# A change to a kernel

A Trainium2 kernel in raw Bass. Each change is traced through the code before it is run; then its result is given, and at the end why.

## The inputs

From the reference program:

~~~python
D_MODEL = 1024
BATCH = 1
SEQ = 1024
DEPTH = 1
EXPAND = 2
D_INNER = EXPAND * D_MODEL
D_CONV = D_INNER // 2
D_RET = D_INNER - D_CONV
RET_HEADS = 4
RET_QK_DIM = 256
RET_V_DIM = D_RET // RET_HEADS
CONV_WIDTH = 31
CHUNK = 128
ROPE_BASE = 10000.0
NORM_EPS = 1e-6
N_IN = 3 * D_CONV + 2 * RET_HEADS * RET_QK_DIM + 2 * D_RET
_first_inputs = first_inputs
_narrow_inputs = first_inputs
CHUNK_2 = 64
D_MIX = D_MODEL
HEAD_DIM = 64
GROUP_W = D_MIX // 4
A_GROUPS = GROUP_W // HEAD_DIM
A_BLOCK = 128
B_HEADS = GROUP_W // HEAD_DIM
B_PREV_CHUNKS = 8
B_BAND = (B_PREV_CHUNKS + 1) * CHUNK_2
REL_CLIP = 128
C_HEADS = GROUP_W // HEAD_DIM
IDX_HEADS = 8
IDX_DIM = 64
TOPK_MAX = 256
Q_BLOCK = 128
T5_BUCKETS = 32
T5_MAX_DIST = 128
N_MEM = 256
M_HEADS = GROUP_W // HEAD_DIM
DEEPNORM_ALPHA = (2 * DEPTH) ** 0.25
DEEPNORM_BETA = (8 * DEPTH) ** -0.25
LN_EPS = 1e-5
D_IN = sum(SPLITS)
_first_inputs_2 = second_inputs
_narrow_inputs_2 = second_inputs
CHUNK_3 = 64
D_FF = 2816
def setup_inputs(seed=0):
    out = dict(first_inputs(seed))
    for name, value in second_inputs(seed + 1).items():
        if name != "x":
            out[name + "_2"] = value
    for name, value in third_inputs(seed + 2).items():
        if name != "x":
            out[name + "_3"] = value
    return out
def setup_inputs(seed=0):
    import zlib
    import numpy as np
    out = dict(_drawn_inputs(seed))
    spreads = {}
    factors = {}
    for name, (base, spread) in spreads.items():
        noise = np.random.default_rng([zlib.crc32(name.encode()), seed]).standard_normal(out[name].shape)
        drawn = base * np.exp(spread * noise) if base else spread * noise
        out[name] = __import__('jax').numpy.asarray(drawn.astype(out[name].dtype))
    for name, factor in factors.items():
        out[name] = (out[name] * factor).astype(out[name].dtype)
    return out
~~~

## The kernel

This version passes the check below. Parts that the changes do not touch are left out, as marked.

~~~python
from contextlib import ExitStack
import numpy as np
import concourse.bass as bass
from concourse import mybir
F32 = mybir.dt.float32
F32R = mybir.dt.float32r
I32 = mybir.dt.int32
ACT = mybir.ActivationFunctionType
ALU = mybir.AluOpType
AXX = mybir.AxisListType.X
P = 128
S = 1024
D = 1024
KT = D // P
TT = S // P
HALF = 512
# ... lines 17 to 25 left out
D_FF = 2816
FT = D_FF // P
# ... lines 28 to 42 left out
class Count:
    def __init__(self, eng, sem):
        self.eng, self.sem, self.n = eng, sem, 0
    def then(self, ins):
        self.n += 1
        ins.then_inc(self.sem, 1)
        self.eng.wait_ge(self.sem, self.n)
    def mark(self, ins):
        self.n += 1
        ins.then_inc(self.sem, 1)
    def settle(self):
        self.eng.wait_ge(self.sem, self.n)
def bcast(ap, offset, n, reps=P):
    return bass.AP(ap.tensor, offset, [[0, reps], [1, n]])
def build(nc, a, out):
    top = ExitStack()
    held = []
    def sem(name):
        held.append(nc.alloc_semaphore(name))
        return held[-1]
# ... lines 63 to 66 left out
    def at(kb, name, shape, dt=F32):
        size = 4 * int(np.prod(shape[1:]))
        assert kb * 1024 + size <= 206 * 1024, (name, kb, size)
        return nc.alloc_sbuf_tensor_at(name, shape, dt, offset=17 * 1024 + int(kb * 1024))
    with top:
# ... lines 72 to 76 left out
        eps5 = at(4.125, "eps5", [P, 1])
        ones_col = at(4.1875, "ones_col", [P, 1])
        wt = at(5, "wt", [P, 2, KT, P])
        pair = [top.enter_context(nc.psum_tensor(f"pair{i}", [P, 2, HALF], F32)) for i in range(4)]
# ... lines 81 to 83 left out
        def flat(pr):
            return pr[:, :, :].rearrange("p a b -> p (a b)")
# ... lines 86 to 115 left out
        with nc.Block() as block:
            @block.sync
            def _(sp):
                sp.dma_start(cols[:], a["cols"]).then_inc(consts_in, 16)
                sp.dma_start(ident[:], a["ident"]).then_inc(consts_in, 16)
                sp.dma_start(adab[:], bcast(a["ada_b"], 0, 3 * D)).then_inc(consts_in, 16)
                for k in range(KT):
                    if k >= 3:
                        sp.wait_ge(ada_used, k - 2)
                    sp.dma_start(ada[:, k % 3, :], a["ada_w"][k * P:(k + 1) * P, :]).then_inc(ada_in[k % 3], 16)
                first_tiles(sp, a["w_conv"], 0, glu_w)
            @block.scalar
            def _(act):
                act.dma_start(x_sb[:], a["x"].rearrange("(t p) d -> p t d", p=P)).then_inc(x_in, 16)
                act.wait_ge(consts_in, 48)
                nc.scalar.activation(cact[:], col("c"), ACT.Silu).then_inc(cact_done, 1)
                act.wait_ge(x_in, 16)
                for t in range(TT):
                    if t:
                        act.wait_ge(ss_done, t)
                    nc.scalar.activation(junk[:], x_sb[:, t, :], ACT.Square,
                                         accum_out=ss[:, t:t + 1]).then_inc(ss_done, 1)
                act.wait_ge(ss_done, TT)
                act.wait_ge(eps_set, 1)
                nc.scalar.activation(rstd[:], ss[:], ACT.Sqrt, bias=eps6[:], scale=1.0 / D).then_inc(std_done, 1)
                act.wait_ge(diag_done, 1)
                for k in range(KT):
                    act.wait_ge(xt_done, k + 1)
                    if k >= 2:
                        act.wait_ge(u_lo_ok, k - 1)
                    nc.scalar.activation(u_raw[:, k % 2, :], flat(pair[(3 + k) % 4]), ACT.Identity,
                                         bias=msum[:, k:k + 1], scale=g1[:, k:k + 1]).then_inc(xt_free, 1)
            @block.vector
            def _(dve):
                chain = Count(dve, dve1)
# ... lines 151 to 184 left out
            def _(pe):
                for k in range(KT):
                    pe.wait_ge(cb_done, KT)
                    pe.wait_ge(ada_in[k % 3], 16 * (k // 3 + 1))
                    for n in range(6):
                        last = nc.tensor.matmul(pair[n // 2][:, n % 2, :], cb[:, k, :],
                                                ada[:, k % 3, n * HALF:(n + 1) * HALF],
                                                start=(k == 0), stop=(k == KT - 1))
                    if k < KT - 1:
                        last.then_inc(ada_used, 1)
                last.then_inc(mod_done, 1)
                pe.wait_ge(xn_done, TT)
                pe.wait_ge(consts_in, 48)
                for k in range(KT):
                    if k == 1:
                        pe.wait_ge(diag_done, 1)
                    if k >= 4:
                        pe.wait_ge(xt_free, k - 3)
                    for t in range(TT):
                        last = nc.tensor.transpose(pair[(3 + k) % 4][:, t // 4, (t % 4) * P:(t % 4 + 1) * P],
                                                   x_sb[:, t, k * P:(k + 1) * P], ident[:])
                    last.then_inc(xt_done, 1)
# ... lines 207 to 224 left out
        def split_tiles(pool, parts, n, ready, hi_ok, split, used, base):
            w_hi, w_lo = parts
# ... lines 227 to 236 left out
        def products(bank, w, x, k, n_k, first=True, last=True):
# ... lines 238 to 422 left out
        def first_vector(dve):
# ... lines 424 to 458 left out
            def deviation():
                dve.wait_ge(std_ok, 1)
                nc.vector.reciprocal(inv[:], inv[:]).then_inc(inv_ok, 1)
# ... lines 462 to 703 left out
        def ret_vector(dve):
            chain = Count(dve, ret_dve)
# ... lines 706 to 769 left out
        def project_out(tag, lhs, w_tile, w_order, w_loads, res_src, xt, tmp, small, g_bc, b_bc, g_src, b_src, dst,
# ... lines 771 to 802 left out
            def run_tensor(pe, tail=()):
# ... lines 804 to 811 left out
                def product(n, k, t, h):
                    bank = pair[t % 2][:, h, :]
# ... lines 814 to 881 left out
            def run_vector(dve):
                chain = Count(dve, own)
# ... lines 884 to 976 left out
        def out_sync(sp):
# ... lines 978 to 981 left out
            def residual(t):
                sp.dma_start(xo[t % 3][:], a["x"][t * P:(t + 1) * P, :]).then_inc(res_in[t % 3], 16)
            def store(t):
                sp.wait_ge(h_ok, t + 1)
                sp.dma_start(h2[t * P:(t + 1) * P, :], xo[t % 3][:]).then_inc(h2_out[t % 3], 16)
# ... lines 987 to 1114 left out
        def out_vector(dve):
            def add(j, t):
# ... lines 1117 to 1301 left out
        def mix_tensor(pe):
            def row_projection(step, n):
                c0, c1 = row_columns(n)
                pe.wait_ge(row_lo, step + 1)
                for t in range(TT):
# ... lines 1307 to 1309 left out
                    bank = row_bank(j)[:, 0:c1 - c0]
# ... lines 1311 to 1442 left out
        def mix_vector(dve):
            chain = Count(dve, a_own)
            ROWS_AT = [2, 4, 5, 6, 7, 9, 10, 11]
            def row_low(step, n):
                dve.wait_ge(row_hi, step + 1)
                nc.vector.tensor_tensor(w_row[n][2][:], w_row[n][1][:], w_row[n][0][:].bitcast(F32),
                                        ALU.subtract).then_inc(row_lo, 1)
            def row_evacuation(step, t):
# ... lines 1451 to 1453 left out
                nc.vector.tensor_tensor(row2[:, t, c0:c1], row_bank(j)[:, 0:c1 - c0], b_row[:, c0:c1],
                                        ALU.add).then_inc(row_ok, 1)
# ... lines 1456 to 1469 left out
            def gate_norm():
# ... lines 1471 to 1473 left out
                for t in range(TT):
                    nc.vector.scalar_tensor_tensor(row2[:, t, 0:MEM], row2[:, t, 0:MEM], rva[:, t:t + 1], a_b_bc[:],
                                                   ALU.mult, ALU.add).then_inc(a_v_ok, 1)
            def gate_product(c):
# ... lines 1478 to 1480 left out
                nc.vector.tensor_tensor(u, flat(pair[c]), u, ALU.mult).then_inc(a_mul, 1)
# ... lines 1482 to 1502 left out
            for n, (t, g) in enumerate(logits):
# ... lines 1504 to 1509 left out
                else:
                    dve.wait_ge(acc_ok, n)
                    nc.vector.scalar_tensor_tensor(sc, relu[:, n % 2, 0:w], iws[:, t, g:g + 1], sc, ALU.mult,
                                                   ALU.add).then_inc(acc_ok, 1)
# ... lines 1514 to 1525 left out
            nc.vector.tensor_scalar(thr, found, TOPK - 0.5, 1.0, ALU.is_ge, ALU.subtract).then_inc(thr_ok, 1)
# ... lines 1527 to 1553 left out
            nc.vector.tensor_scalar(room, found, -1.0, float(TOPK), ALU.mult, ALU.add).then_inc(tie_step, 1)
            for n in range(TIES_AHEAD):
                tie_operation(dve, n)
        def tie_operation(dve, n):
# ... lines 1558 to 1563 left out
            elif i == 1:
                nc.vector.tensor_tensor_scan(out=x, data0=ones_col[:].broadcast_to([P, (t + 1) * P]), data1=x, initial=0.0,
                                             op0=ALU.mult, op1=ALU.add).then_inc(tie_step, 1)
# ... lines 1567 to 1572 left out
            else:
                nc.vector.tensor_scalar(sc, sc, 1.0, -NEG, ALU.subtract, ALU.mult).then_inc(tie_step, 1)
# ... lines 1575 to 1604 left out
        for n in range(N_ITEMS):
            tiles = width(n) // P
# ... lines 1607 to 1643 left out
        def attend_tensor(pe):
            def scores(n):
                g, t, p = at_items[n]
                first, _ = g["span"](t)
# ... lines 1648 to 1663 left out
            def transposes(n):
                for u in units_of[n]:
                    _, hh, k0, count = units[u]
# ... lines 1667 to 1674 left out
            def values(n):
                g, t, p = at_items[n]
                first, tiles = g["span"](t)
# ... lines 1678 to 1698 left out
        def attend_scalar(act):
            def exponent(n, hh):
# ... lines 1701 to 1705 left out
                nc.scalar.activation(s_, s_ if g["bias"] else score_view(n, hh), ACT.Exp,
                                     bias=nmax[:, n % 2 * 2 + hh:n % 2 * 2 + hh + 1],
                                     accum_out=sums[:, n % 4 * 2 + hh:n % 4 * 2 + hh + 1]).then_inc(ex_ok, 1)
            def copies(n, hh):
                for u in units_of[n]:
                    _, h_, k0, count = units[u]
# ... lines 1712 to 1716 left out
                    nc.scalar.activation(at_items[n][0]["pt"][:, n % 2 * 2 + hh, k0 * P:(k0 + count) * P],
                                         t_bank[u % 2][:, 0:count * P], ACT.Copy).then_inc(pt_ok, 1)
# ... lines 1719 to 1724 left out
        def attend_vector(dve):
            def maxima(n, hh):
# ... lines 1727 to 1734 left out
                else:
                    if n >= 2:
                        dve.wait_ge(attr_mm, last_unit[n - 2])
                    bias, mask = g["bias"](2 * p + hh, t, w), g["mask"](t)
                    if mask is None:
                        nc.vector.tensor_tensor_reduce(out=s_, in0=p_, in1=bias, scale=1.0, scalar=LOWEST,
                                                       op0=ALU.add, op1=ALU.max, accum_out=m_).then_inc(maxed, 1)
                        dve.wait_ge(maxed, biased[n] + hh + 1)
                        dve.sem_inc(drained, 1)
                    else:
                        nc.vector.tensor_tensor(s_, p_, bias, ALU.add).then_inc(drained, 1)
                        dve.wait_ge(drained, biased[n] + hh + 1)
                        dve.wait_ge(tie_step, 1 + 6 * (t - 1))
                        nc.vector.tensor_tensor_reduce(out=s_, in0=s_, in1=mask, scale=1.0, scalar=LOWEST,
                                                       op0=ALU.add, op1=ALU.max, accum_out=m_).then_inc(maxed, 1)
                    dve.wait_ge(maxed, biased[n] + hh + 1)
                    nc.vector.tensor_scalar(nmax[:, i:i + 1], m_, -1.0, None, ALU.mult).then_inc(sc_max, 1)
            def reciprocals(n):
# ... lines 1753 to 1756 left out
                nc.vector.reciprocal(rsum[:, at0:at0 + 2], sums[:, at0:at0 + 2]).then_inc(inv_sums, 1)
                dve.wait_ge(inv_sums, n + 1)
                nc.vector.tensor_copy(sums_rep[:, n % 2, :, :], rsum[:, at0:at0 + 2].rearrange(
                    "p (h o) -> p h o", o=1).broadcast_to([P, 2, 64])).then_inc(rs_ok, 1)
            def mix(n):
                g, t, p = at_items[n]
                tok = slice(t * P, (t + 1) * P)
# ... lines 1764 to 1790 left out
        with nc.Block() as block:
            @block.sync
            def _(sp):
                first_sync(sp)
                ret_sync(sp)
                out_sync(sp)
                mix_sync(sp)
                attend_sync(sp)
            @block.tensor
            def _(pe):
                first_tensor(pe)
                ret_tensor(pe)
                out_tensor(pe)
                mix_tensor(pe)
                attend_tensor(pe)
            @block.scalar
            def _(act):
                first_scalar(act)
                ret_scalar(act)
                out_scalar(act)
                mix_scalar(act)
                attend_scalar(act)
            @block.vector
            def _(dve):
                first_vector(dve)
                ret_vector(dve)
                out_vector(dve)
                mix_vector(dve)
                attend_vector(dve)
            @block.gpsimd
            def _(pool):
                ret_gpsimd(pool)
                mix_gpsimd(pool)
# ... lines 1824 to 1830 left out
        def first_of_third(sp):
            for n in range(2):
                sp.dma_start(wt[:, n, :, :], w3_tile(n).rearrange("p (k c) -> p k c", k=KT)).then_inc(p3_w[n], 16)
        h3 = nc.dram_tensor("h3", (S, D), F32, kind="Internal").ap()
        ALPHA = float(2.0 ** 0.25)
        second_out = project_out("out2", lambda k, t: mixedT[:, k, t * P:(t + 1) * P], lambda k: w_o2[:, k, :],
# ... lines 1837 to 1840 left out
                    bias=(at(169, "bo2", [P, D]), a["b_out2"]),
# ... lines 1842 to 1886 left out
        def items_in(w):
            first = PER_TILE * (w - FIRST_WINDOW) + LOOK
# ... lines 1889 to 1913 left out
        with nc.Block() as block:
            @block.sync
            def _(sp):
                second_out[0](sp)
                sp.wait_ge(second_mm, TT)
                for n in range(2, N_J3):
                    if n >= 3:
                        sp.wait_ge(tile3_mm, n - 2)
                    src = w3_tile(n).rearrange("p (k c) -> p k c", k=KT) if n < N_T3 else a["w_i3"][:, n - N_T3, :]
                    sp.dma_start(p3_raw[n % 3] if n < N_T3 else raw_slot(n), src).then_inc(p3_w[n % 3], 16)
                sp.wait_ge(i_mm, TT)
                for k in (0, 2):
                    sp.dma_start(w_o3[:, k:k + 2, :], a["w_out3"][:, k:k + 2, :]).then_inc(wo3_early, 16)
            @block.gpsimd
            def _(pool):
                def low(n):
                    pool.wait_ge(w3_hi, n + 1)
                    nc.gpsimd.tensor_tensor(half_slot3(p3_lo[n % 3], n), raw_slot(n),
                                            half_slot3(p3_hi(n), n).bitcast(F32), ALU.subtract).then_inc(w3_lo, 1)
# ... lines 1933 to 1955 left out
            def _(pe):
                def level(n):
# ... lines 1958 to 1960 left out
                    bank = pair[2 + n % 2]
# ... lines 1962 to 1973 left out
                    for c in range(TT):
                        tok = slice(c * P, (c + 1) * P)
# ... lines 1976 to 2041 left out
                for c in range(TT):
                    tok = slice(c * P, (c + 1) * P)
# ... lines 2044 to 2065 left out
            def _(act):
                def high(n):
# ... lines 2068 to 2072 left out
                    nc.scalar.activation(half_slot3(p3_hi(n), n), raw_slot(n), ACT.Copy).then_inc(w3_hi, 1)
# ... lines 2074 to 2088 left out
                def rows(n):
# ... lines 2090 to 2092 left out
                    nc.scalar.activation(decay(n), flat(pair[2 + n % 2]), ACT.Copy).then_inc(rows_ok, 1)
# ... lines 2094 to 2099 left out
                for w in range(N_T3):
# ... lines 2101 to 2113 left out
                    nc.scalar.activation(p3[:, P3_ORDER[w], :], flat(p3_pair(w)),
                                         (ACT.Copy, ACT.Silu, ACT.Sigmoid, ACT.Silu)[P3_ORDER[w] // 4]).then_inc(p3_out, 1)
# ... lines 2116 to 2118 left out
                for i, t in enumerate(I_ORDER):
                    if t % 2 == 0:
                        act.wait_ge(i_mm, i + 1)
                        nc.scalar.activation(vi[:, t, :], pair[t // 2][:, t % 2, :], ACT.Copy).then_inc(i_out, 1)
                for c in range(TT):
# ... lines 2124 to 2131 left out
                    nc.scalar.activation(sd3, ms3, ACT.Sqrt, bias=eps6[:], scale=1.0 / P).then_inc(sd3_ok, 1)
# ... lines 2133 to 2137 left out
            def _(dve):
# ... lines 2139 to 2169 left out
                def forget(h):
                    f = p3[:, FT3 + h, :]
                    dve.wait_ge(p3_out, 6 + 2 * h)
                    nc.vector.tensor_scalar(f, f, lbs[:, 6, h:h + 1], lbs[:, 5, h:h + 1], ALU.mult,
                                            ALU.add).then_inc(forget_ok, 1)
# ... lines 2175 to 2177 left out
                    nc.vector.tensor_scalar(kT3[:, h % 2, :], f, -1.0, 1.0, ALU.mult, ALU.add).then_inc(forget_ok, 1)
                def cumulate(h):
                    f = p3[:, FT3 + h, :]
                    dve.wait_ge(ln_ok, h + 1)
                    for c in range(TT):
                        last = nc.vector.tensor_tensor_scan(out=f[:, c * P:(c + 1) * P],
                                                            data0=ones_col[:].broadcast_to([P, P]),
                                                            data1=f[:, c * P:(c + 1) * P], initial=0.0,
                                                            op0=ALU.mult, op1=ALU.add)
                    last.then_inc(cum_ok, 1)
                    dve.wait_ge(cum_ok, h + 1)
                def difference(n):
# ... lines 2190 to 2198 left out
                    nc.vector.tensor_tensor(e, b, b[:, :, m - 1:m].broadcast_to([P, S // size, size]),
                                            ALU.subtract).then_inc(diff_ok, 1)
# ... lines 2201 to 2212 left out
                def merge(n):
# ... lines 2214 to 2219 left out
                    if kind == "diag":
                        nc.vector.copy_predicated(score[:, h, :].rearrange("p (c s) -> p c s", s=P),
                                                  masks[:, 0:1, :].broadcast_to([P, TT, P]),
                                                  flat(pair[2 + n % 2]).rearrange("p (c s) -> p c s", s=P))\
# ... lines 2224 to 2228 left out
                    nc.vector.copy_predicated(to, m_.broadcast_to([P, TT, 64 // m, m]),
# ... lines 2230 to 2246 left out
                for i, t in enumerate(I_ORDER):
# ... lines 2248 to 2250 left out
                chain = Count(dve, own3)
                chain.then(nc.vector.memset(state3[:], 0.0))
                dve.wait_ge(el_ok, HEADS)
                def gate(c):
                    dve.wait_ge(ot3_mm, c + 1)
                    tok = slice(c * P, (c + 1) * P)
                    nc.vector.scalar_tensor_tensor(y3T[:, 4:8, tok],
                                                   pair[2][:, 0, :].rearrange("p (h s) -> p h s", s=P),
                                                   col("hgrn_gnorm"), p3[:, GT:GT + HEADS, tok], ALU.mult,
                                                   ALU.mult).then_inc(y3_ok, 1)
                for c in range(TT):
                    if c < TT - 1:
                        dve.wait_ge(st3_mm, c + 1)
                        dve.wait_ge(o3_mm, c + 1)
                        for h in range(HEADS):
                            nc.vector.scalar_tensor_tensor(state3[:, h, :], state3[:, h, :], elast[:, h, c:c + 1],
                                                           pair[1][:, 0, h * P:(h + 1) * P], ALU.mult,
                                                           ALU.add).then_inc(st3_ok, 1)
                    dve.wait_ge(sd3_ok, c + 1)
                    chain.then(nc.vector.reciprocal(rs3, sd3))
# ... lines 2271 to 2280 left out
        h4 = nc.dram_tensor("h4", (S, D), F32, kind="Internal").ap()
        up_w = [sem(f"up_w{s}") for s in range(2)]
        third_out = project_out("out3", lambda k, t: y3T[:, k, t * P:(t + 1) * P], lambda k: w_o3[:, k, :],
                    list(range(KT)), [(w_o3[:, k:k + 2, :], a["w_out3"][:, k:k + 2, :], k) for k in (4, 6)], h3,
                    at(148, "xt3", [P, 2, D]), None, at(160, "small6", [P, 32]), at(161, "lg3", [P, D]),
                    at(165, "lb3", [P, D]), a["ln1_g"], a["ln1_b"], h4, hT=h4T, alpha=ALPHA,
                    prefetch=lambda sp: first_tiles(sp, a["w_up"], 0, up_w), early=(wo3_early, 32),
                    split={"raw": y3T, "x": (h4T[0], at(84, "y3_lo", [P, KT, S], F32R)),
                           "w": (at(169, "w_o3_hi", [P, KT, D], F32R), at(116, "w_o3_lo", [P, KT, D], F32R))})
        gT = at(80, "gT", [P, FT, S])
        ua = at(168, "ua", [P, 4, S])
        up_parts = (at(184, "up_hi", [P, 2, KT, P], F32R), at(192, "up_lo", [P, 2, KT, P], F32R))
        up_first = [[at(kb, f"up_{name}{i}", [P, KT, P], F32R)[:] for kb, name in pl]
                    for i, pl in enumerate((((156, "hi"), (80, "lo")), ((201, "hi"), (9, "lo"))))]
        up_pairs = (3, 0, 1, 2)
        third_mm, third_stored = third_out[4:]
# ... lines 2297 to 2302 stand in the diff
                third_out[0](sp)
                for n in (2, 3):
                    sp.wait_ge(*((up_split, 3) if n == 2 else (up_mm, 4)))
                    sp.dma_start(wt[:, n % 2, :, :], a["w_up"][n, :, :].rearrange("p (k c) -> p k c", k=KT))\
                        .then_inc(up_w[n % 2], 16)
                load_tiles(sp, a["w_up"], 4, 2 * FT - 4, up_w, up_split, 4)
                sp.wait_ge(up_split, 2 + 2 * FT)
# ... lines 2310 to 2315 stand in the diff
                for n in range(4):
                    w_hi, w_lo = up_first[n] if n < 2 else [x[:, n % 2, :, :] for x in up_parts]
                    pool.wait_ge(up_w[n % 2], 16 * (n // 2 + 1))
                    if n >= 2:
                        pool.wait_ge(third_mm, TT)
                    nc.gpsimd.tensor_tensor(w_hi, wt[:, n % 2, :, :], ones_col[:].rearrange(
                        "p (a b) -> p a b", b=1).broadcast_to([P, KT, P]), ALU.mult).then_inc(up_hi, 1)
# ... lines 2323 to 2328 stand in the diff
                def up_half(n, h):
                    w = up_first[n] if n < 2 else [x[:, n % 2, :, :] for x in up_parts]
                    for k in range(KT):
                        last = products(pair[up_pairs[n]][:, h, :], [x[:, k, :] for x in w],
                                        [x[:, k, h * HALF:(h + 1) * HALF] for x in h4T], k, KT)
                    if h:
                        last.then_inc(up_mm, 1)
                def first_tokens(pe):
                    for n in range(2):
                        pe.wait_ge(up_split, n + 3)
                        up_half(n, 0)
                def last_tokens(pe):
                    for n in range(2):
                        up_half(n, 1)
                third_out[1](pe, tail=(first_tokens, last_tokens))
                for n in (2, 3):
                    pe.wait_ge(up_split, n + 3)
# ... lines 2346 to 2351 stand in the diff
                third_out[2](act)
                act.sem_inc(gelu_ok, 1)
                with act.Fori(0, FT // 2) as i:
                    for j in range(4):
                        act.wait_ge(up_mm, i * 4 + (j + 3))
                        act.wait_ge(g_ok, i * 2 + (j // 2 + 1))
                        nc.scalar.activation(ua[:, j, :], flat(pair[up_pairs[j]]), ACT.Identity,
                                             bias=cols[:, bass.ds(i * 4 + (b0 + j), 1)],
                                             scale=cols[:, bass.ds(i * 4 + (w0 + 4 * FT + j), 1)]).then_inc(lin_ok, 1)
                        if j % 2:
# ... lines 2362 to 2367 stand in the diff
                third_out[3](dve)
# ... lines 2369 to 2375 stand in the diff
                                                       cols[:, bass.ds(i * 4 + (w0 + 2 * FT + j), 1)], ua[:, j, 1:],
                                                       ALU.mult, ALU.add).then_inc(cv_step, 1)
                        dve.wait_ge(cv_step, i * 4 + (j + 1))
                        nc.vector.scalar_tensor_tensor(ua[:, j, 2:], flat(pair[up_pairs[j]])[:, 0:S - 2],
                                                       cols[:, bass.ds(i * 4 + (w0 + j), 1)], ua[:, j, 2:],
# ... lines 2381 to 2520 stand in the diff
    large = 8 + (np.log(nf / np.float32(8)) / np.float32(np.log(16.0)) * np.float32(8)).astype(np.int32)
    return np.where(rel > 0, 16, 0) + np.where(n < 8, n, np.minimum(large, 15))
def tiled(w):
    k, n = w.shape
    return np.ascontiguousarray(w.reshape(k // P, P, n // P, P).transpose(2, 1, 0, 3)).reshape(n // P, P, k)
def rows(w):
    k, n = w.shape
    return np.ascontiguousarray(w.reshape(k // P, P, n).transpose(1, 0, 2))
def columns(v):
    return v.reshape(-1, P).T
def shape_constants():
# ... lines 2532 to 2547 left out
    return {
        "ident": np.eye(P, dtype=f), "cosT": np.cos(theta).astype(f), "sinT": np.sin(theta).astype(f),
        "ret_mask": mask.astype(f), "qk_dec": np.concatenate([qdec, kdec], 1).astype(f),
        "levels": lev, "pool_inv": np.ascontiguousarray(np.broadcast_to(inv[None], (P, 4, 16))),
    }
def layout(x):
# ... lines 2554 to 2564 left out
    up = np.arange(2 * FT).reshape(2, FT).T.reshape(-1)
    rel_c = t5_bucket(np.arange(S) - (S - P) - q_pos)
    packed = {
# ... lines 2568 to 2574 left out
        "conv_w_3": x["conv_w_3"][0].reshape(3, 2 * FT, P)[:, up].transpose(2, 0, 1).reshape(P, -1),
        "conv_b_3": columns(x["conv_b_3"][0])[:, up],
    }
    sent = {
        "cols": np.concatenate([packed[n] for n, _ in COLUMNS], axis=1),
# ... lines 2580 to 2592 left out
        "w_up": tiled(x["w_up_3"][0])[up], "w_down": rows(x["w_down_3"][0]),
        "ln2_g": x["ln2_g_3"], "ln2_b": x["ln2_b_3"],
# ... lines 2595 to 2608 left out
~~~

## The check

Each version is built for the chip and then run in the instruction-level simulator with its race detector on. The run must end, and the outputs must be finite and agree with the reference within bounds. A version can fail by a data race, a semaphore race, a deadlock, NaN or inf, wrong values, a read of memory that it has not written, or a refusal by the build. The simulator fills memory that was never written with NaN and refuses most reads of bytes that still belong to an earlier tile.

## Change 1, to the kernel above

~~~diff
--- before.py
+++ after.py
@@ -2297,6 +2297,211 @@
         dn_w = [sem(f"dn_w{s}") for s in range(2)]
         up_mm, lin_ok, up_free, gelu_ok, g_ok, cv_step, up_hi, up_split = (sem(x) for x in (
             "up_mm", "lin_ok", "up_free", "gelu_ok", "g_ok", "cv_step", "up_hi_ok", "up_split"))
+        NG = TT // 2
+        TAPER = 4
+        N_DN = 2 * FT
+        dn_parts = (at(16, "dn_hi", [P, 2, KT, P], F32R), at(24, "dn_lo", [P, 2, KT, P], F32R))
+        g_parts = (at(32, "g_hi", [P, 2, HALF], F32R), at(36, "g_lo", [P, 2, HALF], F32R))
+        dn_first = [[at(kb, f"dn_{name}_first{s}", [P, KT, P], F32R)[:] for kb, name in pl]
+                    for s, pl in enumerate((((200, "hi"), (164, "lo")), ((184, "hi"), (192, "lo"))))]
+        g_first = [at(kb, f"g_{name}_first", [P, HALF], F32R)[:] for kb, name in ((204, "hi"), (13, "lo"))]
+        dn_taper = (at(184, "dn_hi_taper", [P, TAPER, KT, P], F32R), at(168, "dn_lo_taper", [P, TAPER, KT, P], F32R))
+        g_taper = [[at(80 + 4 * (TAPER * part + j), f"g_taper{part}{j}", [P, HALF], F32R)[:] for j in range(TAPER)]
+                   for part in range(2)]
+        xd = at(40, "xd", [P, TT, D])
+        lg_d = at(72, "lg_d", [P, D])
+        lb_d = at(76, "lb_d", [P, D])
+        small7 = at(204, "small7", [P, 96])
+        st_d = small7[:, 0:48].rearrange("p (t h s) -> p t h s", t=NG, s=6)
+        mv_d = small7[:, 48:56].rearrange("p (t s) -> p t s", s=2)
+        sd_d, rv_d = small7[:, 56:60], small7[:, 60:64]
+        dn_first_hi, dn_hi_ok, dn_lo_ok, dn_used, dn_mm, dn_res, dn_vec = (sem(x) for x in (
+            "dn_first_hi", "dn_hi_ok", "dn_lo_ok", "dn_used", "dn_mm", "dn_res", "dn_vec"))
+        xd_in = [sem(f"xd_in{g}") for g in range(2)]
+        dn_var, dn_sd, dn_own, dn_h, dn_out = (sem(x) for x in ("dn_var", "dn_sd", "dn_own", "dn_h", "dn_out"))
+        def g_half(n, g):
+            return gT[:, n, g * HALF:(g + 1) * HALF]
+        def down_sync(sp):
+            def residual(g):
+                for t in range(g * NG, (g + 1) * NG):
+                    sp.dma_start(xd[:, t, :], h4[t * P:(t + 1) * P, :]).then_inc(xd_in[g], 16)
+            def store(t):
+                sp.wait_ge(dn_h, t + 1)
+                sp.dma_start(out[t * P:(t + 1) * P, :], xd[:, t, :]).then_inc(dn_out, 16)
+            for n in range(2, N_DN):
+                sp.wait_ge(dn_lo_ok, 2 * n - 3)
+                sp.dma_start(wt[:, n % 2, :, :], a["w_down"][:, n % FT, :].rearrange("p (k c) -> p k c", k=KT))\
+                    .then_inc(dn_w[n % 2], 16)
+                if n in (8, FT):
+                    residual(0 if n == 8 else 1)
+                if n >= FT + 10 and n % 2 == 0 and (n - FT - 10) // 2 < NG:
+                    store((n - FT - 10) // 2)
+            for t in range(NG, TT):
+                store(t)
+            sp.wait_ge(dn_out, 16 * TT)
+        def down_scalar(act):
+            act.dma_start(lg_d[:], bcast(a["ln2_g"], 0, D)).then_inc(dn_vec, 16)
+            act.dma_start(lb_d[:], bcast(a["ln2_b"], 0, D)).then_inc(dn_vec, 16)
+            def high_parts(g, i):
+                for s in range(2):
+                    act.wait_ge(dn_w[s], i * 16 + (g * FT // 2 + 1) * 16)
+                    act.wait_ge(dn_used, i * 2 + (g * FT + s + 1))
+                    nc.scalar.activation(dn_parts[0][:, s, :, :], wt[:, s, :, :], ACT.Copy).then_inc(dn_hi_ok, 1)
+                    nc.scalar.activation(g_parts[0][:, s, :], gT[:, bass.ds(i * 2 + s, 1), g * HALF:(g + 1) * HALF]
+                                         .rearrange("p o s -> p (o s)"), ACT.Copy).then_inc(dn_hi_ok, 1)
+            def deviations(first, last):
+                act.wait_ge(dn_var, 1 if first < NG else first - NG + 2)
+                nc.scalar.activation(sd_d[:, first % NG:first % NG + last - first],
+                                     mv_d[:, first % NG:first % NG + last - first, 1], ACT.Sqrt,
+                                     bias=eps5[:]).then_inc(dn_sd, 1)
+            act.wait_ge(g_ok, 2 + FT)
+            with act.Fori(1, FT // 2) as i:
+                high_parts(0, i)
+            with act.Fori(0, 3) as i:
+                high_parts(1, i)
+            deviations(0, NG)
+            with act.Fori(3, FT // 2 - TAPER // 2) as i:
+                high_parts(1, i)
+            for j in range(TAPER):
+                n = N_DN - TAPER + j
+                act.wait_ge(dn_w[n % 2], 16 * (n // 2 + 1))
+                act.wait_ge(dn_used, n - 1 if n < N_DN - TAPER + 2 else N_DN - TAPER + 1)
+                nc.scalar.activation(dn_taper[0][:, j, :, :], wt[:, n % 2, :, :], ACT.Copy).then_inc(dn_hi_ok, 1)
+                nc.scalar.activation(g_taper[0][j], g_half(n % FT, 1), ACT.Copy).then_inc(dn_hi_ok, 1)
+            for t in range(NG, TT):
+                deviations(t, t + 1)
+        def down_gpsimd(pool):
+            ones = ones_col[:].rearrange("p (a b) -> p a b", b=1).broadcast_to([P, KT, P])
+            for s in range(2):
+                w_hi, w_lo = dn_first[s]
+                g_hi, g_lo = g_first if s == 0 else [x[:, 1, :] for x in g_parts]
+                pool.wait_ge(dn_w[s], 16)
+                if s:
+                    pool.wait_ge(up_mm, 2 + 2 * FT - 1)
+                nc.gpsimd.tensor_tensor(w_hi, wt[:, s, :, :], ones, ALU.mult).then_inc(dn_first_hi, 1)
+                pool.wait_ge(dn_first_hi, 2 * s + 1)
+                nc.gpsimd.tensor_tensor(w_lo, wt[:, s, :, :], w_hi.bitcast(F32), ALU.subtract).then_inc(dn_lo_ok, 1)
+                pool.wait_ge(g_ok, 2 + s + 1)
+                if s:
+                    pool.wait_ge(up_mm, 2 + 2 * FT)
+                nc.gpsimd.tensor_tensor(g_hi, g_half(s, 0), ones_col[:].broadcast_to([P, HALF]),
+                                        ALU.mult).then_inc(dn_first_hi, 1)
+                pool.wait_ge(dn_first_hi, 2 * s + 2)
+                nc.gpsimd.tensor_tensor(g_lo, g_half(s, 0), g_hi.bitcast(F32), ALU.subtract).then_inc(dn_lo_ok, 1)
+            for g, first, last in ((0, 1, FT // 2), (1, 0, FT // 2 - TAPER // 2)):
+                with pool.Fori(first, last) as i:
+                    for s in range(2):
+                        pool.wait_ge(dn_hi_ok, i * 4 + (g * 2 * FT + 2 * s - 2))
+                        nc.gpsimd.tensor_tensor(dn_parts[1][:, s, :, :], wt[:, s, :, :],
+                                                dn_parts[0][:, s, :, :].bitcast(F32),
+                                                ALU.subtract).then_inc(dn_lo_ok, 1)
+                        nc.gpsimd.tensor_tensor(g_parts[1][:, s, :],
+                                                gT[:, bass.ds(i * 2 + s, 1), g * HALF:(g + 1) * HALF]
+                                                .rearrange("p o s -> p (o s)"),
+                                                g_parts[0][:, s, :].bitcast(F32),
+                                                ALU.subtract).then_inc(dn_lo_ok, 1)
+            for j in range(TAPER):
+                n = N_DN - TAPER + j
+                pool.wait_ge(dn_hi_ok, 2 * n - 2)
+                nc.gpsimd.tensor_tensor(dn_taper[1][:, j, :, :], wt[:, n % 2, :, :], dn_taper[0][:, j, :, :].bitcast(F32),
+                                        ALU.subtract).then_inc(dn_lo_ok, 1)
+                nc.gpsimd.tensor_tensor(g_taper[1][j], g_half(n % FT, 1), g_taper[0][j].bitcast(F32),
+                                        ALU.subtract).then_inc(dn_lo_ok, 1)
+        def down_tensor(pe):
+            pe.sem_inc(dn_used, 2)
+            def token_tile(t, w, x, start, stop):
+                tok = slice(t * P, (t + 1) * P)
+                for h in range(2):
+                    bank = pair[t][:, h, :]
+                    w_ = [v[:, 4 * h:4 * h + 4, :].rearrange("p a b -> p (a b)") for v in w]
+                    nc.tensor.matmul(bank, x[0][:, tok], w_[0], start=start, stop=False)
+                    nc.tensor.matmul(bank, x[0][:, tok], w_[1], start=False, stop=False)
+                    last = nc.tensor.matmul(bank, x[1][:, tok], w_[0], start=False, stop=stop)
+                return last
+            def steps(g, i, first, last_):
+                for s in range(2):
+                    pe.wait_ge(dn_lo_ok, i * 4 + (g * 2 * FT + 2 * s + 2))
+                    for t in range(NG):
+                        if g and first and s == 0:
+                            pe.wait_ge(dn_res, t + 1)
+                        end = last_ and s == 1
+                        last = token_tile(t, [x[:, s, :, :] for x in dn_parts], [x[:, s, :] for x in g_parts],
+                                          first and s == 0, end)
+                        if end:
+                            last.then_inc(dn_mm, 1)
+                    if end:
+                        pe.wait_ge(dn_mm, (g + 1) * NG)
+                        pe.sem_inc(dn_used, 1)
+                    else:
+                        last.then_inc(dn_used, 1)
+            for s in range(2):
+                pe.wait_ge(dn_lo_ok, 2 * s + 2)
+                for t in up_pairs:
+                    if s == 0:
+                        pe.wait_ge(up_free, 4 + 2 * FT - 3 + up_pairs.index(t))
+                    last = token_tile(t, dn_first[s], g_first if s == 0 else [x[:, 1, :] for x in g_parts], s == 0, False)
+                last.then_inc(dn_used, 1)
+            with pe.Fori(1, FT // 2 - 1) as i:
+                steps(0, i, False, False)
+            steps(0, FT // 2 - 1, False, True)
+            steps(1, 0, True, False)
+            with pe.Fori(1, FT // 2 - TAPER // 2) as i:
+                steps(1, i, False, False)
+            for t in range(NG):
+                for j in range(TAPER):
+                    if t == 0:
+                        pe.wait_ge(dn_lo_ok, 2 * (N_DN - TAPER + j) + 2)
+                    last = token_tile(t, [x[:, j, :, :] for x in dn_taper], [x[j] for x in g_taper], False, j == TAPER - 1)
+                last.then_inc(dn_mm, 1)
+        def down_vector(dve):
+            chain = Count(dve, dn_own)
+            def residual(t):
+                dve.wait_ge(dn_mm, t + 1)
+                nc.vector.scalar_tensor_tensor(xd[:, t, :], xd[:, t, :], ALPHA, flat(pair[t % NG]), ALU.mult,
+                                               ALU.add).then_inc(dn_res, 1)
+            def statistics(t):
+                dve.wait_ge(dn_res, t + 1)
+                for h in range(2):
+                    chain.mark(nc.vector.bn_stats(st_d[:, t % NG, h, :], xd[:, t, h * HALF:(h + 1) * HALF]))
+            def mean_variance(t):
+                return nc.vector.bn_aggr(mv_d[:, t % NG, :], st_d[:, t % NG, :, :].rearrange("p h s -> p (h s)"))
+            def centre(t):
+                chain.mark(nc.vector.scalar_tensor_tensor(xd[:, t, :], xd[:, t, :], mv_d[:, t % NG, 0:1],
+                                                          lg_d[:], ALU.subtract, ALU.mult))
+            def offset(t):
+                nc.vector.scalar_tensor_tensor(xd[:, t, :], xd[:, t, :], rv_d[:, t % NG:t % NG + 1], lb_d[:],
+                                               ALU.mult, ALU.add).then_inc(dn_h, 1)
+            dve.wait_ge(xd_in[0], 16 * NG)
+            for t in range(NG):
+                residual(t)
+            for t in range(NG):
+                statistics(t)
+            chain.settle()
+            for t in range(NG):
+                last = mean_variance(t)
+            last.then_inc(dn_var, 1)
+            dve.wait_ge(dn_var, 1)
+            dve.wait_ge(dn_vec, 32)
+            for t in range(NG):
+                centre(t)
+            dve.wait_ge(dn_sd, 1)
+            chain.mark(nc.vector.reciprocal(rv_d, sd_d))
+            chain.settle()
+            for t in range(NG):
+                offset(t)
+            dve.wait_ge(xd_in[1], 16 * NG)
+            dve.wait_ge(dn_h, NG)
+            for t in range(NG, TT):
+                residual(t)
+                statistics(t)
+                chain.settle()
+                mean_variance(t).then_inc(dn_var, 1)
+                dve.wait_ge(dn_var, t - NG + 2)
+                centre(t)
+                dve.wait_ge(dn_sd, t - NG + 2)
+                chain.mark(nc.vector.reciprocal(rv_d[:, t % NG:t % NG + 1], sd_d[:, t % NG:t % NG + 1]))
+                chain.settle()
+                offset(t)
         with nc.Block() as block:
             @block.sync
             def _(sp):
@@ -2310,6 +2515,7 @@
                 for n in range(2):
                     sp.dma_start(wt[:, n, :, :], a["w_down"][:, n, :].rearrange("p (k c) -> p k c", k=KT))\
                         .then_inc(dn_w[n], 16)
+                down_sync(sp)
             @block.gpsimd
             def _(pool):
                 pool.sem_inc(up_split, 2)
@@ -2323,6 +2529,7 @@
                     pool.wait_ge(up_hi, n + 1)
                     nc.gpsimd.tensor_tensor(w_lo, wt[:, n % 2, :, :], w_hi.bitcast(F32), ALU.subtract).then_inc(up_split, 1)
                 split_tiles(pool, up_parts, 2 * FT - 4, up_w, up_hi, up_split, up_mm, 4)
+                down_gpsimd(pool)
             @block.tensor
             def _(pe):
                 pe.sem_inc(up_mm, 2)
@@ -2346,6 +2553,7 @@
                     for h in range(2):
                         up_half(n, h)
                 multiply_split(pe, up_parts, h4T, 2 * FT - 4, up_split, up_mm, up_free, 4, 4, pairs=up_pairs)
+                down_tensor(pe)
             @block.scalar
             def _(act):
                 w0, b0 = COL["conv_w_3"][0], COL["conv_b_3"][0]
@@ -2362,6 +2570,7 @@
                             act.wait_ge(up_free, i * 4 + (4 + j))
                             nc.scalar.activation(ua[:, j - 1, :], ua[:, j - 1, :],
                                                  ACT.Gelu_apprx_tanh).then_inc(gelu_ok, 1)
+                down_scalar(act)
             @block.vector
             def _(dve):
                 w0 = COL["conv_w_3"][0]
@@ -2369,7 +2578,7 @@
                 dve.wait_ge(third_stored, 16 * TT)
                 dve.sem_inc(up_free, 4)
                 dve.sem_inc(g_ok, 2)
-                with dve.Fori(0, FT // 2) as i:
+                def gated_pair(i, closing=False):
                     for j in range(4):
                         dve.wait_ge(lin_ok, i * 4 + (j + 1))
                         nc.vector.scalar_tensor_tensor(ua[:, j, 1:], flat(pair[up_pairs[j]])[:, 0:S - 1],
@@ -2381,140 +2590,15 @@
                                                        ALU.mult, ALU.add).then_inc(up_free, 1)
                         if j % 2:
                             dve.wait_ge(up_free, i * 4 + (j + 5))
+                            if closing and j == 3:
+                                dve.wait_ge(dn_used, 3)
                             dve.wait_ge(gelu_ok, i * 2 + (j // 2 + 2))
                             nc.vector.tensor_tensor(gT[:, bass.ds(i * 2 + j // 2, 1), :].rearrange("p o s -> p (o s)"),
                                                     ua[:, j - 1, :], ua[:, j, :], ALU.mult).then_inc(g_ok, 1)
-        NG = TT // 2
-        dn_parts = (at(16, "dn_hi", [P, 2, KT, P], F32R), at(24, "dn_lo", [P, 2, KT, P], F32R))
-        g_parts = (at(32, "g_hi", [P, 2, HALF], F32R), at(36, "g_lo", [P, 2, HALF], F32R))
-        xd = at(40, "xd", [P, TT, D])
-        lg_d = at(72, "lg_d", [P, D])
-        lb_d = at(76, "lb_d", [P, D])
-        small7 = at(168, "small7", [P, 96])
-        st_d = small7[:, 0:48].rearrange("p (t h s) -> p t h s", t=NG, s=6)
-        mv_d = small7[:, 48:56].rearrange("p (t s) -> p t s", s=2)
-        sd_d, rv_d = small7[:, 56:60], small7[:, 60:64]
-        dn_hi_ok, dn_lo_ok, dn_used, dn_mm, dn_res, dn_vec = (sem(x) for x in (
-            "dn_hi_ok", "dn_lo_ok", "dn_used", "dn_mm", "dn_res", "dn_vec"))
-        xd_in = [sem(f"xd_in{g}") for g in range(2)]
-        dn_var, dn_sd, dn_own, dn_h, dn_out = (sem(x) for x in ("dn_var", "dn_sd", "dn_own", "dn_h", "dn_out"))
-        with nc.Block() as block:
-            @block.sync
-            def _(sp):
-                def residual(g):
-                    for t in range(g * NG, (g + 1) * NG):
-                        sp.dma_start(xd[:, t, :], h4[t * P:(t + 1) * P, :]).then_inc(xd_in[g], 16)
-                def store(t):
-                    sp.wait_ge(dn_h, t + 1)
-                    sp.dma_start(out[t * P:(t + 1) * P, :], xd[:, t, :]).then_inc(dn_out, 16)
-                for n in range(2, 2 * FT):
-                    sp.wait_ge(dn_lo_ok, 2 * n - 3)
-                    sp.dma_start(wt[:, n % 2, :, :], a["w_down"][:, n % FT, :].rearrange("p (k c) -> p k c", k=KT))\
-                        .then_inc(dn_w[n % 2], 16)
-                    if n in (8, FT):
-                        residual(0 if n == 8 else 1)
-                    if n >= FT + 10 and n % 2 == 0 and (n - FT - 10) // 2 < NG:
-                        store((n - FT - 10) // 2)
-                for t in range(NG, TT):
-                    store(t)
-                sp.wait_ge(dn_out, 16 * TT)
-            @block.scalar
-            def _(act):
-                act.dma_start(lg_d[:], bcast(a["ln2_g"], 0, D)).then_inc(dn_vec, 16)
-                act.dma_start(lb_d[:], bcast(a["ln2_b"], 0, D)).then_inc(dn_vec, 16)
-                def high_parts(g, i):
-                    for s in range(2):
-                        act.wait_ge(dn_w[s], i * 16 + (g * FT // 2 + 1) * 16)
-                        act.wait_ge(dn_used, i * 2 + (g * FT + s + 1))
-                        nc.scalar.activation(dn_parts[0][:, s, :, :], wt[:, s, :, :], ACT.Copy).then_inc(dn_hi_ok, 1)
-                        nc.scalar.activation(g_parts[0][:, s, :], gT[:, bass.ds(i * 2 + s, 1), g * HALF:(g + 1) * HALF]
-                                             .rearrange("p o s -> p (o s)"), ACT.Copy).then_inc(dn_hi_ok, 1)
-                def deviation(g):
-                    act.wait_ge(dn_var, g + 1)
-                    nc.scalar.activation(sd_d, mv_d[:, :, 1], ACT.Sqrt, bias=eps5[:]).then_inc(dn_sd, 1)
-                with act.Fori(0, FT // 2) as i:
-                    high_parts(0, i)
-                with act.Fori(0, 3) as i:
-                    high_parts(1, i)
-                deviation(0)
-                with act.Fori(3, FT // 2) as i:
-                    high_parts(1, i)
-                deviation(1)
-            @block.gpsimd
-            def _(pool):
-                for g in range(2):
-                    with pool.Fori(0, FT // 2) as i:
-                        for s in range(2):
-                            pool.wait_ge(dn_hi_ok, i * 4 + (g * 2 * FT + 2 * s + 2))
-                            nc.gpsimd.tensor_tensor(dn_parts[1][:, s, :, :], wt[:, s, :, :],
-                                                    dn_parts[0][:, s, :, :].bitcast(F32),
-                                                    ALU.subtract).then_inc(dn_lo_ok, 1)
-                            nc.gpsimd.tensor_tensor(g_parts[1][:, s, :],
-                                                    gT[:, bass.ds(i * 2 + s, 1), g * HALF:(g + 1) * HALF]
-                                                    .rearrange("p o s -> p (o s)"),
-                                                    g_parts[0][:, s, :].bitcast(F32),
-                                                    ALU.subtract).then_inc(dn_lo_ok, 1)
-            @block.tensor
-            def _(pe):
-                pe.sem_inc(dn_used, 2)
-                def steps(g, i, first, last_):
-                    for s in range(2):
-                        pe.wait_ge(dn_lo_ok, i * 4 + (g * 2 * FT + 2 * s + 2))
-                        for t in range(NG):
-                            if g and first and s == 0:
-                                pe.wait_ge(dn_res, t + 1)
-                            for h in range(2):
-                                tok = slice(t * P, (t + 1) * P)
-                                bank = pair[t][:, h, :]
-                                w = [x[:, s, 4 * h:4 * h + 4, :].rearrange("p a b -> p (a b)") for x in dn_parts]
-                                x = [x[:, s, tok] for x in g_parts]
-                                end = last_ and s == 1
-                                nc.tensor.matmul(bank, x[0], w[0], start=first and s == 0, stop=False)
-                                nc.tensor.matmul(bank, x[0], w[1], start=False, stop=False)
-                                last = nc.tensor.matmul(bank, x[1], w[0], start=False, stop=end)
-                            if end:
-                                last.then_inc(dn_mm, 1)
-                        if end:
-                            pe.wait_ge(dn_mm, (g + 1) * NG)
-                            pe.sem_inc(dn_used, 1)
-                        else:
-                            last.then_inc(dn_used, 1)
-                for g in range(2):
-                    steps(g, 0, True, False)
-                    with pe.Fori(1, FT // 2 - 1) as i:
-                        steps(g, i, False, False)
-                    steps(g, FT // 2 - 1, False, True)
-            @block.vector
-            def _(dve):
-                chain = Count(dve, dn_own)
-                for g in range(2):
-                    tiles = range(g * NG, (g + 1) * NG)
-                    dve.wait_ge(xd_in[g], 16 * NG)
-                    for t in tiles:
-                        dve.wait_ge(dn_mm, t + 1)
-                        nc.vector.scalar_tensor_tensor(xd[:, t, :], xd[:, t, :], ALPHA, flat(pair[t % NG]), ALU.mult,
-                                                       ALU.add).then_inc(dn_res, 1)
-                    for t in tiles:
-                        dve.wait_ge(dn_res, t + 1)
-                        for h in range(2):
-                            chain.mark(nc.vector.bn_stats(st_d[:, t % NG, h, :], xd[:, t, h * HALF:(h + 1) * HALF]))
-                    chain.settle()
-                    if g:
-                        dve.wait_ge(dn_sd, g)
-                    for t in tiles:
-                        last = nc.vector.bn_aggr(mv_d[:, t % NG, :], st_d[:, t % NG, :, :].rearrange("p h s -> p (h s)"))
-                    last.then_inc(dn_var, 1)
-                    dve.wait_ge(dn_var, g + 1)
-                    dve.wait_ge(dn_vec, 32)
-                    for t in tiles:
-                        chain.mark(nc.vector.scalar_tensor_tensor(xd[:, t, :], xd[:, t, :], mv_d[:, t % NG, 0:1],
-                                                                  lg_d[:], ALU.subtract, ALU.mult))
-                    dve.wait_ge(dn_sd, g + 1)
-                    chain.mark(nc.vector.reciprocal(rv_d, sd_d))
-                    chain.settle()
-                    for t in tiles:
-                        nc.vector.scalar_tensor_tensor(xd[:, t, :], xd[:, t, :], rv_d[:, t % NG:t % NG + 1], lb_d[:],
-                                                       ALU.mult, ALU.add).then_inc(dn_h, 1)
+                with dve.Fori(0, FT // 2 - 1) as i:
+                    gated_pair(i)
+                gated_pair(FT // 2 - 1, closing=True)
+                down_vector(dve)
 def t5_bucket(rel):
     n = np.abs(rel)
     nf = np.maximum(n, 1).astype(np.float32)
~~~

### Trace

1. The hunks, in order.
- Hunk 1 brings the down-projection forward as functions. It adds `dn_first`, `g_first`, `dn_taper`, `g_taper` and the semaphore `dn_first_hi`, and moves `small7` from 168 to 204. Steps 0 and 1 are split on Pool, and the last four steps run tile by tile.
- The next five hunks append `down_sync`, `down_gpsimd`, `down_tensor` and `down_scalar` to the queues of the up-projection's block, and open `gated_pair`.
- The last hunk adds `dve.wait_ge(dn_used, 3)` before the last gate product, peels the last trip, calls `down_vector`, and deletes the old block with its boundary.

2. The map in KiB. `wt` is 5..13, `g_lo_first` 13..15, `dn_parts` 16..32, `g_parts` 32..40, `xd` 40..72, `lg_d`/`lb_d` 72..80. `gT` is 80..168 (22 slots of 4), `ua` 168..184, `up_hi` 184..192, `up_lo` 192..200. `dn_first[0]` is 200..204 and 164..168; `dn_first[1]` is 184..188 and 192..196. `g_hi_first` is 204..206, exactly the assert's limit. `dn_taper` is 184..200 and 168..184. `g_taper` takes the first 2 KiB of `gT` slots 0 to 7. Other names of 13..16 are in omitted lines; no printed line contradicts that use.

3. Can Pool write 200..204 and 164..168 too early? It waits `dn_w[0]` at 16, and the sync queue issues that load after `up_split` reaches `2 + 2 * FT` = 46. Pool has also finished `split_tiles`, whose slot reuse waits on `up_mm`. Tile 1's matmuls, which read `up_first` hi at 201..205, are therefore long done. The third projection's `lb3` (165..169) is read by Vector before it issues `sem_inc(up_free, 4)`, and later tiles depend on that. Closed.

4. `dn_first[0]` lo sits on `gT` slot 21. Slot 21 is written only in `gated_pair(10, closing=True)` at j = 3, after `dn_used` 3. PE starts with `sem_inc(dn_used, 2)`, so the third count is the last matmul of step 0. The Trainium skill's TensorE page states that matmuls complete in program order, so this count covers all of step 0's reads.

5. Does that wait form a cycle? PE step 0 needs `dn_lo_ok` 2 (Pool: `dn_w[0]` and `g_ok` 3, which is slot 0) and `up_free` 45, 46, 47, 48 for pairs 3, 0, 1, 2. Tile n raises `up_free` to n + 5, so these are tiles 40 to 43, the last users of those pairs. Vector raises `up_free` to 48 before it waits on `dn_used`. No edge leads back, so there is no deadlock, and a pair is not overwritten before its last Vector read. Scalar's reads of the pairs precede that through `lin_ok`.

6. Step 1 on Pool. `up_mm` is n + 3 after tile n, by Scalar's `i * 4 + (j + 3)`. The wait for 45 is tile 42, the last user of slot 0 of `up_parts`, exactly where `dn_first[1]` lies. `g_parts` slot 1 at 34..36 waits for 46, so every up matmul has ended. `g_half(1, 0)` waits for `g_ok` 4. The lo subtractions wait for `dn_first_hi` 1, 2, 3, 4 after each hi. Each new Pool operand is in SBUF.

7. The counts of the main loop. Step m ends with `dn_lo_ok` 2m + 2, `dn_hi_ok` 2m − 2 (Scalar begins at step 2) and `dn_used` m + 3.
- First trip, i = 1, g = 0, s = 0: Scalar waits `dn_w[0]` 32 and `dn_used` 3, Pool waits `dn_hi_ok` 4 − 2 = 2, PE waits `dn_lo_ok` 6. All match m = 2.
- Middle trip, g = 1, i = 3, s = 0, m = 28: `dn_w` 48 + 192 = 240 = 16·15, `dn_used` 6 + 23 = 29, `dn_hi_ok` 12 + 42 = 54, `dn_lo_ok` 12 + 46 = 58. All match.
- Last trip, i = 8, s = 1, m = 39: Pool waits 32 + 44 = 76 = 2·39 − 2.
Scalar's `dn_used` m + 1 is step m − 2, the previous user of the slot; at m = 3 it covers the `g_parts` slot 1 that step 1 read.

8. Reload of `wt`. Step n's DMA waits `dn_lo_ok` 2n − 3, which is `w_lo` of step n − 2, the last read of that slot; Pool's hi for steps 0 and 1 precedes it, and Scalar's hi precedes it through `dn_hi_ok`. Only one DMA per `dn_w[s]` is in flight, so the Trainium skill's DMA page's warning about one semaphore shared by DMAs in flight does not bite.

9. Without the block boundary, what guards `h4T` and `ua`? Scalar's last up trip waits `up_mm` 40 + 6 = 46, then it loads `lg_d`/`lb_d`. It waits `g_ok` 24 before `dn_parts`, and 24 is all of `gT`. `residual(0)` waits `dn_lo_ok` 13, which descends from those. `h4` reaches DRAM before Vector's `third_stored` wait, on which `up_free` depends, so reading it back is ordered.

10. The taper, n = 40 to 43. Scalar waits `dn_w` 336, 336, 352, 352 and `dn_used` 39, 40, 41, 41. Step 38 gives 41, so none is out of reach. Are the buffers free? `dn_taper` hi was last read in step 1. Lo on `ua` follows `g_ok` 24 through Scalar. `g_taper` covers tokens 0..511 of slots 0..7, whose Scalar and Pool use ended in the first pass; the second pass reads offset 2 KiB on. The four g slots still needed, 18 to 21, lie elsewhere. Pool waits 78, 80, 82, 84 and PE waits 82, 84, 86, 88; these equal 2n − 2 and 2n + 2.

11. PE loops. The first pass runs steps 0 and 1 outside the loop, then i = 1..9 and 10. The second runs i = 0, then 1..8, then four taper steps: 22 per pass. `start` is true only in step 0 and in step 22, where `dn_res` 1..4 guards the banks. The taper stops at j = 3 and raises `dn_mm` to 5..8. Vector reads `pair[0]` while PE writes `pair[1]`: different banks. The `sem_inc` after step 21 follows a wait for `dn_mm` 4, so it cannot overtake its matmuls.

12. Vector's tail. For t = 4, `dn_mm` 5, `dn_res` 5, `settle`, `dn_var` 2; Scalar waits 4 − 4 + 2 = 2 and raises `dn_sd` to 2; Vector waits 2. At t = 7 all are 5. `mv_d` slot t − 4 was read by Scalar before `dn_sd` 1, and by `centre` before the settle. `sd_d` was read by the settled reciprocal. `rv_d` was read by offsets covered by `dn_wait`'s counterpart `dve.wait_ge(dn_h, NG)`. `small7` on `g_hi_first` is first written after `dn_mm` 4.

13. Correction to step 12: the line is simply `dve.wait_ge(dn_h, NG)`; no other name is involved. Could the stores block the loads? The store at n = 32 waits `dn_h` 1, which needs Scalar's deviation after step 27, whose tiles were loaded earlier. `dn_out` ends at 128. Closed.

14. No fault was found. The riskiest access is `dn_first[0]` lo lying on `gT` slot 21, closed by `dve.wait_ge(dn_used, 3)`. What remains open is the unseen use of 13..15 and the builder's handling of an index expression with constant −2. The forecast is a pass.

Verdict before the run: it passes the check (chance of passing: 83 in 100).

### Result

The version passed the check.

## Why change 1 passed

A near version failed with a semaphore race:

~~~text
SemaphoreRace: Activation (I-19205) increments semaphore 188:dn_hi_ok from 4 to 5 and is not ordered after Pool (I-17663)'s wait for it >= 3, which can be met by Pool (I-17661) (incremented it to 3) and also by this update: on hardware the wait may pass after either.
~~~

From that version to this one:

~~~diff
--- before.py
+++ after.py
@@ -2316,6 +2316,6 @@
         mv_d = small7[:, 48:56].rearrange("p (t s) -> p t s", s=2)
         sd_d, rv_d = small7[:, 56:60], small7[:, 60:64]
-        dn_hi_ok, dn_lo_ok, dn_used, dn_mm, dn_res, dn_vec = (sem(x) for x in (
-            "dn_hi_ok", "dn_lo_ok", "dn_used", "dn_mm", "dn_res", "dn_vec"))
+        dn_first_hi, dn_hi_ok, dn_lo_ok, dn_used, dn_mm, dn_res, dn_vec = (sem(x) for x in (
+            "dn_first_hi", "dn_hi_ok", "dn_lo_ok", "dn_used", "dn_mm", "dn_res", "dn_vec"))
         xd_in = [sem(f"xd_in{g}") for g in range(2)]
         dn_var, dn_sd, dn_own, dn_h, dn_out = (sem(x) for x in ("dn_var", "dn_sd", "dn_own", "dn_h", "dn_out"))
@@ -2379,6 +2379,6 @@
                 if s:
                     pool.wait_ge(up_mm, 2 + 2 * FT - 1)
-                nc.gpsimd.tensor_tensor(w_hi, wt[:, s, :, :], ones, ALU.mult).then_inc(dn_hi_ok, 1)
-                pool.wait_ge(dn_hi_ok, 2 * s + 1)
+                nc.gpsimd.tensor_tensor(w_hi, wt[:, s, :, :], ones, ALU.mult).then_inc(dn_first_hi, 1)
+                pool.wait_ge(dn_first_hi, 2 * s + 1)
                 nc.gpsimd.tensor_tensor(w_lo, wt[:, s, :, :], w_hi.bitcast(F32), ALU.subtract).then_inc(dn_lo_ok, 1)
                 pool.wait_ge(g_ok, 2 + s + 1)
@@ -2386,11 +2386,11 @@
                     pool.wait_ge(up_mm, 2 + 2 * FT)
                 nc.gpsimd.tensor_tensor(g_hi, g_half(s, 0), ones_col[:].broadcast_to([P, HALF]),
-                                        ALU.mult).then_inc(dn_hi_ok, 1)
-                pool.wait_ge(dn_hi_ok, 2 * s + 2)
+                                        ALU.mult).then_inc(dn_first_hi, 1)
+                pool.wait_ge(dn_first_hi, 2 * s + 2)
                 nc.gpsimd.tensor_tensor(g_lo, g_half(s, 0), g_hi.bitcast(F32), ALU.subtract).then_inc(dn_lo_ok, 1)
             for g, first, last in ((0, 1, FT // 2), (1, 0, FT // 2 - TAPER // 2)):
                 with pool.Fori(first, last) as i:
                     for s in range(2):
-                        pool.wait_ge(dn_hi_ok, i * 4 + (g * 2 * FT + 2 * s + 2))
+                        pool.wait_ge(dn_hi_ok, i * 4 + (g * 2 * FT + 2 * s - 2))
                         nc.gpsimd.tensor_tensor(dn_parts[1][:, s, :, :], wt[:, s, :, :],
                                                 dn_parts[0][:, s, :, :].bitcast(F32),
@@ -2403,5 +2403,5 @@
             for j in range(TAPER):
                 n = N_DN - TAPER + j
-                pool.wait_ge(dn_hi_ok, 2 * n + 2)
+                pool.wait_ge(dn_hi_ok, 2 * n - 2)
                 nc.gpsimd.tensor_tensor(dn_taper[1][:, j, :, :], wt[:, n % 2, :, :], dn_taper[0][:, j, :, :].bitcast(F32),
                                         ALU.subtract).then_inc(dn_lo_ok, 1)
~~~

Most fragile is the hand-over of high parts between two engines. Pool makes them for steps 0 and 1; Scalar makes them from step 2.

The near version put both on `dn_hi_ok`. Pool raised it to 3 with the second `w_hi` and waited `2 * s + 1` = 3. Scalar's first increment waits `g_ok` 24, `dn_w[0]` 32 and `dn_used` 3. The last needs only step 0, whose `dn_lo_ok` 2 comes from Pool's s = 0 work. Nothing orders Scalar after Pool's wait for 3, nor after the increment to 3 that the wait counts. With the semaphore at 2, Scalar's increment could satisfy that wait before `w_hi` is written. The message names this pair: Activation's update from 4 to 5 against Pool's wait for `>= 3`. The rule is that a wait must not be one that another engine's increment can meet when the wait does not count that increment and it is ordered after neither the wait nor the increments that the wait counts.

Here Pool increments and waits `dn_first_hi` up to 4, and Scalar alone raises `dn_hi_ok`. Pool's waits fell by 4 accordingly: step 2 waits 4 - 2 = 2, step 40 waits 2·40 - 2 = 78. Scalar's two increments for step 2 bring it to exactly 2.

The aliases are ordered too: `dve.wait_ge(dn_used, 3)` keeps `gT` slot 21 off `dn_first[0]` lo until step 0 has read it.

The trace in hindsight. The forecast was right. Steps 6 and 7 carry it: the separate `dn_first_hi` counts and the recounted `dn_hi_ok` targets. They test values only; neither step asks whether an increment ordered after neither a wait nor the increments it counts can meet that wait, which was the near version's fault.

Step 12 is false in "At t = 7 all are 5": `dn_var` and `dn_sd` are 5, but `dn_mm` and `dn_res` are 8. Its "`dn_wait`'s counterpart" is corrected in step 13.

Steps 3, 6 and 9 lean on left-out `split_tiles`, `multiply_split` or `project_out` lines. Step 14's doubts, the 13..15 region and the -2 constant in Pool's loop wait, are settled for the simulator; a chip was not run.

To carry over. When a second engine takes over the first steps of a producer's work, check that the wait on its own writes cannot be satisfied by an increment that is ordered after neither that wait nor the increments it counts. Give that work its own semaphore, and lower the later targets by the increments moved off.
